# A change to a kernel

A Trainium2 kernel in Tile. Each change is traced through the code before it is run; then its result is given, and at the end why.

## The inputs

From the reference program:

~~~python
D_MODEL = 1024
BATCH = 1
SEQ = 256
DEPTH = 1
N_META = 16
D_SSD = D_MODEL
D_CONF = D_MODEL
D_MIX = D_SSD + D_CONF
SSD_HEADDIM = 64
SSD_HEADS = D_SSD // SSD_HEADDIM
SSD_GROUPS = 4
SSD_HPG = SSD_HEADS // SSD_GROUPS
SSD_STATE = 128
SSD_CONV = 4
SSD_CHUNK = 128
D_XBC = D_SSD + 2 * SSD_GROUPS * SSD_STATE
CONF_KERNEL = 31
D_IN = D_SSD + D_XBC + SSD_HEADS + 2 * D_CONF
PEER_HEADS = 8
PEER_NKEYS = 128
PEER_EXPERTS = PEER_NKEYS * PEER_NKEYS
PEER_DKEY = 256
PEER_TOPK = 16
PEER_BLOCK = 256
EPS = 1e-5
DEPTH_2 = 2
CHUNK = 64
Q_BLOCK = 128
N_MIXERS = 3
NEG_INF = -1e30
REL_BUCKETS = 32
REL_MAX_DIST = 128
REL_HEADS = 16
D_FF = 2816
A_HEADS = 8
A_HD = 64
A_VD = 2 * A_HD
B_HEADS = 16
B_Q_RANK = 256
B_KV_RANK = 256
B_VD = 64
IDX_HEADS = 8
IDX_DIM = 64
TOPK_MAX = 256
C_Q_HEADS = 16
C_KV_HEADS = 2
C_GROUP = C_Q_HEADS // C_KV_HEADS
C_HD = 64
WINDOW = 128
WINDOW_CHUNKS = -(-WINDOW // CHUNK)
C_BEHIND = WINDOW_CHUNKS * CHUNK
_drawn_inputs = setup_inputs
def setup_inputs(seed=0):
    out = dict(first_inputs(seed))
    for name, value in second_inputs(seed + 1).items():
        if name != "x":
            out[name + "_2"] = value
    return out
def setup_inputs(seed=0):
    import zlib
    import numpy as np
    out = dict(_drawn_inputs(seed))
    spreads = {}
    factors = {'ssd_D': 2.938, 'conf_ln_b': 2.92, 'b_q_norm_2': 8.0}
    for name, (base, spread) in spreads.items():
        noise = np.random.default_rng([zlib.crc32(name.encode()), seed]).standard_normal(out[name].shape)
        drawn = base * np.exp(spread * noise) if base else spread * noise
        out[name] = __import__('jax').numpy.asarray(drawn.astype(out[name].dtype))
    for name, factor in factors.items():
        out[name] = (out[name] * factor).astype(out[name].dtype)
    return out
~~~

## The kernel

This version passes the check below. Parts that the changes do not touch are left out, as marked.

~~~python
from contextlib import ExitStack, contextmanager
import numpy as np
import concourse.bass as bass
import concourse.tile as tile
from concourse import mybir
F32 = mybir.dt.float32
F32R = mybir.dt.float32r
I32 = mybir.dt.int32
U32 = mybir.dt.uint32
AF = mybir.ActivationFunctionType
ALU = mybir.AluOpType
AX = mybir.AxisListType
PSUM = bass.MemoryType.PSUM
DRAM = bass.MemoryType.DRAM
P = 128
D = 1024
KD = D // P
S = 256
M = 16
T = M + S
DFF = 2816
KF = DFF // P
NEG = -1e30
GONE = -3e38
TPC = 8
HALF = 4
RB = 3
HB = 5
CUT = 3
LAST = 4
N1 = 4
NPOOL = 7
CONV_LATER = 1200
SHARE_A = 0.7
R0 = 271
PITCH = 320
AT = 64
NPAD = 64
OPAD = 80
QPAD = 112
EPAD = 80
GPADS = (368, 496, 368, 496)
RW = 400
VEC = {}
NVEC = 0
def _vec(name, n):
    global NVEC
    VEC[name] = (NVEC, n)
    NVEC += n
# ... lines 50 to 56 left out
def _tiles(w):
    k, m = w.shape
    return w.reshape(k // P, P, m // P, P).transpose(2, 0, 1, 3).reshape(-1, P, P)
def _tiles_cut(w, at):
    t = _tiles(w)
    kt = w.shape[0] // P
    a = t[: CUT * kt].reshape(CUT, kt, P, P)
    return np.concatenate([a[:, :at].reshape(-1, P, P), a[:, at:].reshape(-1, P, P), t[CUT * kt :]], 0)
def _cols(v):
    return np.ascontiguousarray(v.reshape(-1, P).T)
def weight_tiles(a):
    w_in = a["w_in"][0]
    z, xbc, dt, ca, cg = (w_in[:, 0:1024], w_in[:, 1024:3072], w_in[:, 3072:3088], w_in[:, 3088:4112], w_in[:, 4112:])
    out = []
    def pairs(x, y):
        n = x.shape[1] // P
        tx, ty = _tiles(x), _tiles(y)
        return np.stack([tx.reshape(n, -1, P, P), ty.reshape(n, -1, P, P)], 1).reshape(-1, P, P)
    cp = pairs(ca, cg)
    out.append(cp[: 16 * N1])
    out.append(_tiles(xbc))
    pad = np.zeros((D, P), np.float32)
    pad[:, :16] = dt
# ... lines 80 to 90 left out
    for l in range(2):
# ... lines 92 to 113 left out
        out.append(_tiles(a["ffn2_wo_2"][l]))
    n = sum(len(o) for o in out)
    if n % TPC:
        out.append(np.zeros((-n % TPC, P, P), np.float32))
    al = np.concatenate(out, 0)
    return np.ascontiguousarray(al.reshape(-1, TPC, P, P).transpose(0, 2, 1, 3)).reshape(-1, P, TPC * P)
def vectors(a):
    v = np.zeros((P, NVEC), np.float32)
    def put(name, x):
        o, n = VEC[name]
        v[: x.shape[0], o : o + n] = x
# ... lines 125 to 141 left out
    put("qk0", np.tile(a["a_qk_norm_2"][0, 0], 2)[:, None])
    put("qk1", np.tile(a["a_qk_norm_2"][0, 1], 2)[:, None])
# ... lines 144 to 162 left out
def buckets():
    rel = np.arange(RW) - R0
    n = np.abs(rel)
    large = np.full(RW, 8)
    for lo in (12, 16, 23, 32, 46, 64, 91):
        large += n >= lo
    b = np.where(rel > 0, 16, 0) + np.where(n < 8, n, large)
    return (np.arange(32)[:, None] == b[None, :]).astype(np.float32)
def prepare(a):
    f = np.ascontiguousarray
    ht = np.concatenate([a["meta_tokens"], a["x"][0]], 0).T.reshape(KD, P, T).transpose(1, 0, 2)
    mt = a["meta_tokens_2"].T.reshape(KD, P, M).transpose(1, 0, 2)
    k1 = a["peer_sub_keys_1"][0].transpose(2, 0, 1)
    k2 = a["peer_sub_keys_2"][0].transpose(2, 0, 1)
    uv = a["b_w_uv_2"][0].transpose(1, 0, 2).reshape(2, P, 1024).transpose(1, 0, 2)
    return {
        "ht": f(ht), "mt2": f(mt), "wall": weight_tiles(a), "vecs": vectors(a), "cst": constants(),
        "hot": f(np.concatenate([buckets(), a["rel_bias_2"]], 1)), "keys": f(np.stack([k1, k2], 2)), "uv": f(uv),
    }
class Net:
    def __init__(self, tc, ctx, I, out, dump=None):
        self.tc, self.nc, self.I, self.out = tc, tc.nc, I, out
        self.dump = dump or (lambda name, ap: None)
        nc = self.nc
        self.per = ctx.enter_context(tc.tile_pool(name="per", bufs=1))
        self.wp = ctx.enter_context(tc.tile_pool(name="wp", bufs=1))
        self.tp = ctx.enter_context(tc.tile_pool(name="tp", bufs=1))
        self.dr = ctx.enter_context(tc.tile_pool(name="dr", bufs=1, space=DRAM))
        per = self.per
        self.vecs = per.tile([P, NVEC], F32, name="vecs")
        nc.sync.dma_start(out=self.vecs[:, :KD], in_=I["vecs"][:, :KD])
        self.cst = per.tile([P, 7 * P], F32, name="cst")
# ... lines 195 to 202 left out
        self.ones = per.tile([P, P], F32, name="ones")
        nc.vector.memset(self.ones, 1.0)
        self.eps = {}
        for e in (1e-5, 1e-6):
            t = per.tile([P, 1], F32, name="eps%d" % len(self.eps))
            nc.vector.memset(t, e)
            self.eps[e] = t
        warm = per.tile([P, 1], F32, name="warm")
        nc.scalar.activation(out=warm, in_=self.eps[1e-5], func=AF.Sqrt)
        self.h = per.tile([P, KD, T], F32, name="h")
        per.tile([P, 48], F32, name="upad")
        u = [per.tile([P, KD * PITCH], F32R, name=n) for n in ("uH", "uL")]
        per.tile([P, 80], F32, name="wpad")
# ... lines 216 to 223 left out
        self.turn = 0.0
        self.share = 0.0
        self.factor = None
        self.over = ExitStack()
        self.later = []
    def behind(self, eng):
        return self.tc.issue_after(next(i for i in reversed(self.nc.cur_bb.bb.instructions) if i.engine == eng.engine))
    def vec(self, name, i=0, n=1):
        o, _ = VEC[name]
        return self.vecs[:, o + i : o + i + n]
    def bank(self, tag="mm"):
        return self.ps.tile([P, 512], F32, name=tag, tag=tag, bufs=self.banks[tag])
    @contextmanager
    def psum(self, mm, ax, acc):
        with self.tc.tile_pool(name="ps", bufs=1, space=PSUM) as self.ps:
            self.banks = {"mm": mm, "ax": ax, "acc": acc}
            yield
    def t_(self, tag, bufs=2, n=T, dt=F32):
        return self.tp.tile([P, n], dt, name=tag, tag=tag, bufs=bufs)
    def _load(self, c):
        t = self.wp.tile([P, TPC, P], F32, name="raw", tag="raw", bufs=RB)
        self.nc.sync.dma_start(out=t.rearrange("p t m -> p (t m)"), in_=self.I["wall"][c])
        self.raw[c] = t
    def load_to(self, n):
        while self.loaded < min(n, self.nchunk):
            self._load(self.loaded)
            self.loaded += 1
    def _split(self, g):
        nc = self.nc
        w = self.raw[g // 2][:, (g % 2) * HALF : (g % 2) * HALF + HALF]
        H = self.wp.tile([P, HALF, P], F32R, name="wH", tag="wH", bufs=HB)
        L = self.wp.tile([P, HALF, P], F32R, name="wL", tag="wL", bufs=HB)
        nc.scalar.activation(out=H, in_=w, func=AF.Copy)
        self.turn += self.share
        eng = nc.vector
        if self.turn >= 1.0:
# ... lines 260 to 265 left out
    def wtile(self):
        g, i = divmod(self.pos, HALF)
        self.pos += 1
        self.load_to(g // 2 + RB)
        while self.split < min(g + HB - 1, 2 * self.nchunk) and self.split // 2 < self.loaded:
            self._split(self.split)
            self.split += 1
        self.hl.pop(g - 1, None)
        H, L = self.hl[g]
        return H[:, i], L[:, i]
    def mm3(self, ps, x, kt, a=0, b=None):
        mm = self.nc.tensor.matmul
        for k in range(a, kt if b is None else b):
            H, L = self.wtile()
            xH, xL = x(k)
            mm(ps, H, xH, start=(k == 0), stop=False)
            mm(ps, H, xL, start=False, stop=False)
            mm(ps, L, xH, start=False, stop=(k == kt - 1))
    def flush(self, all=False):
        todo, self.later = self.later, []
        for wait, f in todo:
            if wait and not all:
                self.later.append((wait - 1, f))
            else:
                f()
    def linear(self, mt, kt, x, n, evac, tags=("mm",)):
        for m in range(mt):
            ps = self.bank(tags[m % len(tags)])[:, :n]
            self.mm3(ps, x, kt)
            self.flush()
            evac(m, ps)
    def linear_cut(self, mt, kt, at, x, n, evac):
        ps = [self.bank()[:, :n] for _ in range(CUT)]
        for m in range(CUT):
            self.mm3(ps[m], x, kt, 0, at)
        for m in range(CUT):
            self.mm3(ps[m], x, kt, at, kt)
            evac(m, ps[m])
        self.linear(mt - CUT, kt, x, n, lambda m, p: evac(m + CUT, p))
    def pair(self, mt, kt, x, n, evac, second="mm"):
        for m in range(mt):
            a = self.bank()[:, :n]
            self.mm3(a, x, kt)
            b = self.bank(second)[:, :n]
            self.mm3(b, x, kt)
            self.flush()
            evac(m, a, b)
    def hilo(self, H, L, src, scale=1.0):
        nc = self.nc
        nc.scalar.activation(out=H, in_=src, func=AF.Copy, scale=scale)
        if isinstance(scale, float) and scale == 1.0:
            nc.vector.tensor_tensor(out=L, in0=src, in1=H.bitcast(F32), op=ALU.subtract)
        else:
            nc.vector.scalar_tensor_tensor(out=L, in0=src, scalar=scale, in1=H.bitcast(F32), op0=ALU.mult, op1=ALU.subtract)
    def root(self, out, src, scale, eps):
        self.nc.scalar.activation(out=out, in_=src, func=AF.Sqrt, scale=scale, bias=self.eps[eps][: src.shape[0]])
        self.nc.vector.reciprocal(out=out, in_=out)
    def head_sum(self, out, sel, sq, start, stop, wait=0):
        nc = self.nc
        n = sq.shape[-1]
        H, L = (self.bp.tile([P, n], F32R, name=t, bufs=2) for t in ("sqH", "sqL"))
        nc.scalar.activation(out=H, in_=sq, func=AF.Copy)
        nc.gpsimd.tensor_tensor(out=L, in0=sq, in1=H.bitcast(F32), op=ALU.subtract)
        def products():
            nc.tensor.matmul(out, sel, H, start=start, stop=False)
            nc.tensor.matmul(out, sel, L, start=False, stop=stop)
        self.later.append((wait, products))
    def u(self, a=0, b=T):
        if a == M and b == T:
            return lambda k: (self.vH[:, k], self.vL[:, k])
        return lambda k: (self.uH[:, k, a:b], self.uL[:, k, a:b])
    def norm_begin(self, wname, a=0, b=T):
        self.nw, self.na, self.nb = wname, a, b
        self.ssq = self.t_("ssq", 2)
    def norm_tile(self, d):
        nc, a, b = self.nc, self.na, self.nb
        src = self.h[:, d, a:b]
        self.hilo(*self.u(a, b)(d), src, self.vec(self.nw, d))
        if d == 0:
            nc.scalar.activation(out=self.ssq[:, a:b], in_=src, func=AF.Square)
        else:
            sq = self.t_("sq", 3)
            nc.scalar.activation(out=sq[:, a:b], in_=src, func=AF.Square)
            nc.gpsimd.tensor_tensor(out=self.ssq[:, a:b], in0=self.ssq[:, a:b], in1=sq[:, a:b], op=ALU.add)
    def norm_end(self, eps, r=None):
        a, b = self.na, self.nb
        ps = self.bank("ax")[:, : b - a]
        self.nc.tensor.matmul(ps, self.ones, self.ssq[:, a:b], start=True, stop=True)
        if r is None:
            r = self.t_("rstd", 2)
        self.root(r[:, a:b], ps, 1.0 / D, eps)
        return r
    def bias_scratch(self, pool):
        nc = self.nc
        row = self.dr.tile([16, RW], F32, name="brow")
        self.bdram = self.dr.tile([P, 16 * RW], F32, name="bdram")
        hot = pool.tile([P, RW + 16], F32, name="hot", tag="xa", bufs=2)
        nc.scalar.dma_start(out=hot[:32], in_=self.I["hot"])
        yield
        ps = self.bank("ax")
        nc.tensor.matmul(ps[:16, :RW], hot[:32, RW:], hot[:32, :RW], start=True, stop=True)
        vb = pool.tile([16, RW], F32, name="vb")
        nc.scalar.activation(out=vb, in_=ps[:16, :RW], func=AF.Copy)
        nc.scalar.dma_start(out=row, in_=vb)
        nc.scalar.dma_start(out=self.bdram, in_=bass.AP(tensor=row.tensor, offset=row.offset, ap=[[0, P], [1, 16 * RW]]))
    def bias_load(self, pool):
        nc = self.nc
        def view(n, q0, k, hs=slice(0, 16)):
            off = R0 - q0 + hs.start * RW
            return bass.AP(tensor=self.bdram.tensor, offset=self.bdram.offset + off, ap=[[16 * RW - 1, n], [RW, hs.stop - hs.start], [1, k]])
        self.b1 = pool.tile([P, 16, 144], F32, name="b1")
        self.b2 = pool.tile([P, 16, T], F32, name="b2")
        self.b0 = pool.tile([M, 16, M], F32, name="b0")
        def piece(m):
            if m >= 8:
                return
            hs = slice(2 * m, 2 * m + 2)
            with self.behind(nc.sync):
                if m == 0:
                    nc.sync.dma_start(out=self.b0, in_=view(M, 0, M))
                nc.sync.dma_start(out=self.b1[:, hs], in_=view(P, 16, 144, hs))
                nc.sync.dma_start(out=self.b2[:, hs], in_=view(P, 144, T, hs))
            nc.vector.memset(self.b1[0:64, hs, 80:144], NEG)
            nc.vector.memset(self.b2[0:64, hs, 208:272], NEG)
        return piece
    def mixer(self):
        nc = self.nc
        h = self.h
        with ExitStack() as ctx:
            self.share = 0.2
            self.norm_begin("norm_mix")
            for d in range(KD):
                self.norm_tile(d)
            pool = ctx.enter_context(self.tc.tile_pool(name="mx", bufs=1))
            cin = pool.tile([P, KD, 14 + T], F32, name="cin")
            nc.gpsimd.memset(cin[:, :, :14], 0.0)
            cy = pool.tile([P, KD, S], F32, name="cy")
            yH, yL = self.vH, self.vL
            xs = pool.tile([P, 16, T], F32, name="xs")
            sz = pool.tile([P, KD, S], F32, name="sz")
            NU = 2
            pool.tile([P, NPAD], F32, name="npad")
            nH = pool.tile([P, KD, PITCH], F32R, name="nH")[:, :, :T]
            nL = pool.tile([P, KD, PITCH], F32R, name="nL")[:, :, :T]
            un = lambda a=0, b=T: lambda k: (nH[:, k, a:b], nL[:, k, a:b])
            r = None
            def scaled():
                nonlocal r
                r = self.norm_end(1e-5)
                for d in range(KD):
                    t = self.t_("t", 2)
                    nc.vector.scalar_tensor_tensor(out=t, in0=h[:, d], scalar=self.vec("norm_mix", d), in1=r, op0=ALU.mult, op1=ALU.mult)
                    nc.scalar.activation(out=nH[:, d], in_=t, func=AF.Copy)
                    (nc.gpsimd if d % 2 else nc.vector).tensor_tensor(out=nL[:, d], in0=t, in1=nH[:, d].bitcast(F32), op=ALU.subtract)
            def conf0(m, a, b):
                if m == 0:
                    scaled()
                g = self.t_("g", 2)
                nc.vector.tensor_tensor(out=g, in0=b, in1=r, op=ALU.mult)
                nc.scalar.activation(out=g, in_=g, func=AF.Sigmoid)
                nc.vector.tensor_tensor(out=cin[:, m, 14:], in0=a, in1=r, op=ALU.mult)
                nc.gpsimd.tensor_tensor(out=cin[:, m, 14:], in0=cin[:, m, 14:], in1=g, op=ALU.mult)
            def conf(m, a, b):
                g = self.t_("g", 2)
                nc.scalar.activation(out=g, in_=b, func=AF.Sigmoid)
                nc.vector.tensor_tensor(out=cin[:, m, 14:], in0=a, in1=g, op=ALU.mult)
            NPE = 2
            cacc = {}
            def conv_pe(m):
                if m % 2 == 0:
                    cacc[m // 2] = self.bank("acc")
                ps = cacc[m // 2][:, m % 2 * S : m % 2 * S + S]
                for k in range(NPE):
                    dg = pool.tile([P, P], F32, name="dg", bufs=4)
                    nc.scalar.activation(out=dg, in_=self.ident, func=AF.Copy, scale=self.vec("cw_c", m * 31 + k))
                    nc.tensor.matmul(ps, dg, cin[:, m, k : k + S], start=(k == 0), stop=(k == NPE - 1))
            cp = {}
            def conv(ms):
                for k in range(NPE, 31):
                    for m in ms:
                        w = self.vec("cw_c", m * 31 + k)
                        src = cin[:, m, k : k + S]
                        acc = cacc[m // 2][:, m % 2 * S : m % 2 * S + S]
                        if k == NPE:
                            cp[m] = pool.tile([P, S], F32, name="cp", bufs=4)
                            nc.scalar.activation(out=cp[m], in_=src, func=AF.Identity, scale=w, bias=self.vec("cb_c", m))
                        elif k < NPE + NPOOL:
                            t2 = pool.tile([P, S], F32, name="t2", bufs=4)
                            nc.scalar.activation(out=t2, in_=src, func=AF.Copy, scale=w)
                            nc.gpsimd.tensor_tensor(out=cp[m], in0=cp[m], in1=t2, op=ALU.add)
                        else:
                            nc.vector.scalar_tensor_tensor(out=acc, in0=src, scalar=w, in1=acc, op0=ALU.mult, op1=ALU.add)
                for m in ms:
                    nc.vector.tensor_tensor(out=cy[:, m], in0=cacc[m // 2][:, m % 2 * S : m % 2 * S + S], in1=cp[m], op=ALU.add)
            def xbc(m, ps):
                acc = pool.tile([P, RW + 16], F32, name="xa", bufs=2)[:, :T]
                nc.scalar.activation(out=acc, in_=ps, func=AF.Identity, scale=self.vec("cw_x", 4 * m + 3), bias=self.vec("cb_x", m))
                for k in range(3):
                    n = 3 - k
                    nc.vector.scalar_tensor_tensor(out=acc[:, n:], in0=ps[:, : T - n], scalar=self.vec("cw_x", 4 * m + k), in1=acc[:, n:], op0=ALU.mult, op1=ALU.add)
                nc.scalar.activation(out=xs[:, m], in_=acc, func=AF.Silu)
            self.pair(NU, KD, self.u(), T, conf0)
            def conf1(m):
                self.pair(1, KD, un(), T, lambda _, a, b: conf(m, a, b))
                conv_pe(m)
            for m in range(NU):
                conv_pe(m)
            for m in range(NU, N1):
                conf1(m)
            with self.tc.high_priority(-CONV_LATER):
                for m in range(0, N1, 2):
                    conv((m, m + 1))
            self.share = SHARE_A
            self.linear(16, KD, un(), T, xbc)
            bs = self.bias_scratch(pool)
            next(bs)
            dt = pool.tile([16, T], F32, name="dt")
            dta = pool.tile([16, T], F32, name="dta")
            def dtf(m, ps):
                ab = pool.tile([16, T], F32, name="dab")
                nc.vector.tensor_scalar(out=dt, in0=ps[:16], scalar1=self.vec("dtb")[:16], scalar2=None, op0=ALU.add)
                nc.vector.scalar_tensor_tensor(out=ab, in0=dt, scalar=-1.0, in1=dt, op0=ALU.mult, op1=ALU.max)
                nc.scalar.activation(out=ab, in_=ab, func=AF.Exp, scale=-1.0)
                nc.scalar.activation(out=ab, in_=ab, func=AF.Ln, bias=1.0)
                nc.vector.scalar_tensor_tensor(out=dt, in0=dt, scalar=0.0, in1=ab, op0=ALU.max, op1=ALU.add)
                an = pool.tile([P, RW + 16], F32, name="an", tag="xa", bufs=2)[:16, :1]
                nc.scalar.activation(out=an, in_=self.vec("alog")[:16], func=AF.Exp)
                nc.vector.tensor_scalar(out=dta, in0=dt, scalar1=an, scalar2=-1.0, op0=ALU.mult, op1=ALU.mult)
            self.linear(1, KD, un(), T, dtf)
            def zf(m, ps):
                nc.scalar.activation(out=sz[:, m], in_=ps, func=AF.Copy)
            def z2(c):
                self.linear(2, KD, un(M, T), S, lambda m, ps: zf(m + 2 * c, ps))
            ys = pool.tile([P, KD, S], F32, name="ys")
            def gate(q):
                ds = range(4 * q, 4 * q + 4)
                for d in ds:
                    nc.vector.scalar_tensor_tensor(out=ys[:, d], in0=xs[:, d, M:], scalar=self.vec("ssd_D", d), in1=ys[:, d], op0=ALU.mult, op1=ALU.add)
                    nc.scalar.activation(out=sz[:, d], in_=sz[:, d], func=AF.Silu)
                    nc.gpsimd.tensor_tensor(out=ys[:, d], in0=ys[:, d], in1=sz[:, d], op=ALU.mult)
                ps = self.bank("ax")[:2, :S]
                for d in ds:
                    sq = self.t_("sq", 3)[:, :S]
                    nc.scalar.activation(out=sq, in_=ys[:, d], func=AF.Square)
                    i = d // 2 - 2 * q
                    nc.tensor.matmul(ps, self.band1[:, 15 - i : 17 - i], sq, start=(d == ds[0]), stop=(d == ds[-1]))
                rg = pool.tile([P, S], F32, name="rg", bufs=1)
                nc.gpsimd.memset(rg, 0.0)
                self.root(rg[:2], ps, 1.0 / 256, 1e-5)
                ps = self.bank("ax")
                for i in range(2):
                    nc.tensor.matmul(ps[:, i * S : i * S + S], self.ident[:, i : i + 1].to_broadcast([P, P]), rg, start=True, stop=True)
                for d in ds:
                    i = d // 2 - 2 * q
                    nc.vector.scalar_tensor_tensor(out=ys[:, d], in0=ys[:, d], scalar=self.vec("ssd_nw", d), in1=ps[:, i * S : i * S + S], op0=ALU.mult, op1=ALU.mult)
                    self.hilo(yH[:, d], yL[:, d], ys[:, d])
            with self.tc.tile_pool(name="sd", bufs=1) as sp:
                sd = self.ssd(sp, xs, dt, dta, ys)
                rest = [(conf1, m) for m in range(N1, 8)] + [(z2, c) for c in range(4)]
                for c, n in enumerate((2, 2, 1, 1, 0, 1, 1)):
                    next(sd, None)
                    if c == 3:
                        next(bs, None)
                    if c == 5:
                        gate(0)
                    for f, m in [rest.pop(0) for _ in range(n)]:
                        f(m)
                        if f is conf1 and m % 2:
                            with self.tc.high_priority(-CONV_LATER):
                                conv((m - 1, m))
                for _ in sd:
                    pass
                gate(1)
            pool = ctx.enter_context(self.tc.tile_pool(name="my", bufs=1))
            pool.tile([P, 64], F32, name="cpad")
            cH = pool.tile([P, KD, S], F32R, name="cH")
            cL = pool.tile([P, KD, S], F32R, name="cL")
            def layer_norm():
                mean = pool.tile([P, S], F32, name="mean")
# ... lines 545 to 549 left out
                for d in range(KD):
                    nc.vector.tensor_tensor(out=cy[:, d], in0=cy[:, d], in1=mean, op=ALU.subtract)
                    sq = self.t_("sq", 3)[:, :S]
                    nc.scalar.activation(out=sq, in_=cy[:, d], func=AF.Square)
                    nc.tensor.matmul(ps, self.ones, sq, start=(d == 0), stop=(d == KD - 1))
                rs = pool.tile([P, S], F32, name="rs")
                self.root(rs, ps, 1.0 / D, 1e-5)
                for d in range(KD):
# ... lines 558 to 560 left out
                    self.hilo(cH[:, d], cL[:, d], cy[:, d])
            self.dump("ys", ys)
            layer_norm()
            def add(m, ps):
                nc.vector.tensor_tensor(out=h[:, m, M:], in0=ps, in1=h[:, m, M:], op=ALU.add)
            self.linear_cut(8, KD, 4, lambda k: (yH[:, k], yL[:, k]), S, add)
            self.norm_begin("norm_ffn", M, T)
            def add2(m, ps):
                add(m, ps)
                self.norm_tile(m)
            self.linear(8, KD, lambda k: (cH[:, k], cL[:, k]), S, add2)
            self.dump("hA", h)
    def ssd(self, pool, xs, dt, dta, ys):
        nc = self.nc
        prev = pool.tile([P, 16, 64], F32, name="prev")
        span = ((0, M), (M, P), (M + P, P))
        V = {}
        def prep(c):
# ... lines 579 to 583 left out
            tk = pool.tile([P, 2, 16], F32, name="tk", bufs=3)
# ... lines 585 to 589 left out
            acs = pool.tile([P, 16], F32, name="acs", bufs=3)
            nc.vector.tensor_copy(out=acs[:L], in_=ps[:L, :16])
            wst = None
            if c < 2:
                wst = pool.tile([P, 16], F32, name="wst", bufs=2)
# ... lines 595 to 597 left out
            if c < 2:
# ... lines 599 to 601 left out
                bt = pool.tile([P, 4, P], F32, name="bt", bufs=2)
                nc.scalar.activation(out=bt[:L].rearrange("p g n -> p (g n)"), in_=ps[:L], func=AF.Copy)
            if c:
# ... lines 605 to 607 left out
                cb = pool.tile([P, 4, P], F32, name="cb", bufs=2)
                nc.vector.tensor_tensor(out=cb, in0=ps.rearrange("p (g l) -> p g l", l=P), in1=self.tri[:, None, :].to_broadcast([P, 4, P]), op=ALU.mult)
            V[c] = tk, acs, wst, bt, cb
        def front(c, q):
# ... lines 612 to 620 left out
            if c:
                xdt = pool.tile([P, 8, 64], F32, name="xdt", bufs=2)
                nc.vector.tensor_tensor(out=xdt, in0=v, in1=tk[:, 1, hs, None].to_broadcast([P, 8, 64]), op=ALU.mult)
            if c < 2:
                xst = pool.tile([P, 8, 64], F32, name="xst", bufs=2)
                nc.vector.tensor_tensor(out=xst[:L], in0=v, in1=wst[:L, hs, None].to_broadcast([L, 8, 64]), op=ALU.mult)
            if c:
                A = pool.tile([P, 8, P], F32, name="A", bufs=2)
                Mt = pool.tile([P, 8, P], F32, name="Mt", bufs=2)
# ... lines 630 to 639 left out
                if c < 2:
                    cd = pool.tile([P, 8], F32, name="cd", bufs=2)
# ... lines 642 to 651 left out
        def outp(c, q):
            a, L = span[c]
            xdt, xst, A, Mt, cd = V[c, q]
            ps = self.bank("acc")
            for i in range(4):
                for e in range(2):
                    hh = 2 * i + e
                    o = ps[64 * e : 64 * e + 64, i * P : (i + 1) * P]
                    nc.tensor.matmul(o, xdt[:, hh], Mt[:, hh], start=True, stop=False)
                    nc.tensor.matmul(o, prev[:, 8 * q + hh], A[:, hh], start=False, stop=True)
            nc.scalar.activation(out=ys[:, 4 * q : 4 * q + 4, a - M : a - M + L], in_=ps.rearrange("p (i l) -> p i l", l=P), func=AF.Copy)
        def state(c, q):
            L = span[c][1]
# ... lines 665 to 677 left out
        for q in range(2):
            front(0, q)
            state(0, q)
        yield
        prep(1)
        prep(2)
        front(1, 0)
        yield
        front(1, 1)
        outp(1, 0)
        state(1, 0)
        yield
        front(2, 0)
        outp(1, 1)
        state(1, 1)
        yield
        front(2, 1)
        yield
        outp(2, 0)
        yield
        outp(2, 1)
    def peer(self):
        nc = self.nc
        h = self.h
        NT = P
        with ExitStack() as ctx:
            pool = ctx.enter_context(self.tc.tile_pool(name="pr", bufs=1))
            buf = pool.tile([P, NT, S], F32, name="buf")
            hd_ = self.dr.tile([P, KD, S], F32, name="hd")
            sel = [self.t_("g", 2)[:, :S] for _ in range(2)]
            gsel = self.t_("ssq", 2)[:, :S]
            rows = lambda a, b: buf[:, a:b].rearrange("p a b -> p (a b)")
            sc = rows(112, 128).rearrange("p (t m k) -> p t m k", t=2, k=P)
            keys = rows(104, 112).rearrange("p (h w k) -> p h w k", w=2, k=P)
# ... lines 712 to 715 left out
            def carve(*shape):
                nonlocal at
                n = int(np.prod(shape))
                v = small[:, at : at + n]
                at += n
                if len(shape) == 1:
                    return v
                names = "abcd"[: len(shape)]
                return v.rearrange("p (%s) -> p %s" % (" ".join(names), " ".join(names)), **{c: k for c, k in zip(names[1:], shape[1:])})
            self.over.enter_context(self.psum(3, 1, 4))
            r = None
            def qf(m, ps):
                nonlocal r
                if r is None:
                    r = self.norm_end(1e-5)[:, M:]
                q = buf[:, 100 + m % 4]
                nc.vector.tensor_tensor(out=q, in0=ps, in1=r, op=ALU.mult)
                def scores():
                    p2 = self.bank("ax")
                    for tt in range(2):
                        nc.tensor.matmul(p2[:, tt * P : (tt + 1) * P], q[:, tt * P : (tt + 1) * P], keys[:, m // 2, m % 2], start=True, stop=True)
                    nc.scalar.activation(out=sc[:, :, m], in_=p2[:, :S].rearrange("p (t k) -> p t k", k=P), func=AF.Copy)
                self.later.append((0, scores))
            self.linear(16, KD, self.u(M), S, qf)
            nc.scalar.dma_start(out=hd_, in_=h[:, :, M:])
            for d in range(KD):
# ... lines 742 to 754 left out
            def top16(val, idx, src):
                nc.vector.max(out=val[:, :8], in_=src)
                nc.vector.max_index(out=idx[:, :8], in_max=val[:, :8], in_values=src)
                nc.vector.match_replace(out=src, in_to_replace=val[:, :8], in_values=src, imm_value=GONE)
                nc.vector.max(out=val[:, 8:], in_=src)
                nc.vector.max_index(out=idx[:, 8:], in_max=val[:, 8:], in_values=src)
            def route(tt):
                iu, tpu = ii.bitcast(U32), tpo.bitcast(U32)
                for hd in range(8):
                    for w in range(2):
                        top16(v[:, hd, w], iu[:, hd, w], sc[:, tt, 2 * hd + w])
                        yield
                nc.vector.tensor_copy(out=fi, in_=iu)
                nc.vector.tensor_scalar(out=fi[:, :, 0], in0=fi[:, :, 0], scalar1=128.0, scalar2=None, op0=ALU.mult)
                for dst, src in ((cand, v), (cidx, fi)):
                    o = 0
                    for r0, r1, n in ((0, 1, 16), (1, 2, 8), (2, 4, 5), (4, 8, 3), (8, 16, 1)):
# ... lines 772 to 776 left out
                        o += k * n
                    yield
                for hd in range(8):
                    top16(tv[:, hd], tpu[:, hd], cand[:, hd])
                    if hd % 2:
                        yield
                nc.vector.tensor_copy(out=tpf, in_=tpu)
                for q in range(8):
                    qs = slice(q, q + 1)
                    nc.vector.tensor_tensor(out=hot[:, q], in0=tpf[:, q, :, None].to_broadcast([P, 16, 54]), in1=self.iota[:, None, :54].to_broadcast([P, 16, 54]), op=ALU.is_equal)
                    nc.vector.tensor_tensor(out=hot[:, q], in0=hot[:, q], in1=cidx[:, q, None, :].to_broadcast([P, 16, 54]), op=ALU.mult)
                    yield
                    nc.vector.tensor_reduce(out=tpf[:, q], in_=hot[:, q], axis=AX.X, op=ALU.add)
                    yield
                nc.vector.tensor_tensor(out=fi[:, :, 0], in0=tv, in1=tv[:, :, 0:1].to_broadcast([P, 8, 16]), op=ALU.subtract)
                nc.scalar.activation(out=fi[:, :, 0], in_=fi[:, :, 0], func=AF.Exp)
# ... lines 793 to 803 left out
                nc.vector.tensor_copy(out=e[:, 128:256].rearrange("p (h j) -> p h j", j=16), in_=i2)
                yield
                ts = slice(tt * P, (tt + 1) * P)
                p2 = self.bank("ax")
# ... lines 808 to 812 left out
                nc.vector.tensor_copy(out=gsel[:, ts], in_=p2[:, 256:384])
                yield
            flat = h.rearrange("p d t -> p (d t)")
            oh = [flat[:, 1024 * i : 1024 * (i + 1)].rearrange("p (t w k) -> p t w k", w=2, k=P) for i in range(2)]
            def onehot(g):
                o = oh[g % 2]
                ts = slice(4 * g, 4 * g + 4)
                for i in range(2):
                    nc.vector.tensor_tensor(out=o[:, :, i], in0=self.iota[:, None, :].to_broadcast([P, 4, P]), in1=sel[i][:, ts, None].to_broadcast([P, 4, P]), op=ALU.is_equal)
                if g % 4 == 0:
                    nc.vector.tensor_tensor(out=o[:, :, 0], in0=o[:, :, 0], in1=gsel[:, ts, None].to_broadcast([P, 4, P]), op=ALU.mult)
                else:
                    for t in range(4):
                        nc.scalar.activation(out=o[:, t, 0], in_=o[:, t, 0], func=AF.Copy, scale=gsel[:, 4 * g + t : 4 * g + t + 1])
            def gates(g, R):
                o = oh[g % 2]
                ps = self.bank("acc").rearrange("p (i t) -> p i t", t=4)
                for t in range(4):
                    nc.tensor.matmul(ps[:, :, t], o[:, t, 1], o[:, t, 0], start=True, stop=True)
                ts = slice(4 * g, 4 * g + 4)
                nc.vector.tensor_tensor(out=buf[:, :R, ts], in0=ps[:, :R], in1=buf[:, :R, ts], op=ALU.mult)
                if R < NT:
                    nc.scalar.activation(out=buf[:, R:, ts], in_=ps[:, R:], func=AF.Copy)
# ... lines 836 to 839 left out
            def value(r, ps):
                n = 4 * done
                if n < S:
                    nc.scalar.activation(out=buf[:, r, n:], in_=ps[:, n:], func=AF.Gelu)
                if n:
                    t = self.t_("t", 2)
                    nc.scalar.activation(out=t[:, :n], in_=ps[:, :n], func=AF.Gelu)
                    (nc.gpsimd if r % 2 else nc.vector).tensor_tensor(out=buf[:, r, :n], in0=t[:, :n], in1=buf[:, r, :n], op=ALU.mult)
            self.share = 0.5
            for r_ in range(NT):
                self.linear(1, KD, self.u(M), S, lambda m, ps: value(r_, ps))
                pace += 1.5
                while pace >= 1:
                    pace -= 1
                    while work:
                        try:
                            next(work[0])
                            break
                        except StopIteration:
                            work.pop(0)
                if r_ >= 60:
                    assert not work
                    if pend >= 0 and done < S // 4:
                        gates(pend, r_ + 1)
                        done += 1
# ... lines 865 to 867 left out
            assert done == S // 4, done
            self.share = 0.0
            y = [self.bank("acc") for _ in range(4)]
            N0 = NT - LAST
            def act(r):
                i = r % LAST if r < N0 else LAST + r - N0
                t = self.uH[:, i, AT:], self.uL[:, i, AT:]
                self.hilo(*t, buf[:, r])
                acts[r] = t
            def add(r, d):
                H, L = self.wtile()
                o = y[d // 2][:, (d % 2) * S : (d % 2 + 1) * S]
                aH, aL = acts[r]
                for i, (a, b) in enumerate(((H, aH), (H, aL), (L, aH))):
                    nc.tensor.matmul(o, a, b, start=(r == 0 and d % 2 == 0 and i == 0), stop=(r == NT - 1 and i == 2), skip_group_check=True)
                return o
            acts = {}
            act(0)
            act(1)
            for r in range(N0):
                if r + 2 < N0:
                    act(r + 2)
                if N0 - 3 * LAST <= r < N0 and (N0 - r) % 3 == 0:
                    act(NT - (N0 - r) // 3)
                for d in range(KD):
                    add(r, d)
                if r == 4:
                    nc.scalar.dma_start(out=h[:, :, M:], in_=hd_)
                    nc.scalar.dma_start(out=h[:, :, :M], in_=self.I["mt2"])
                    w2 = pool.tile([P, KD], F32, name="w2")
# ... lines 898 to 903 left out
            def u(d):
                self.hilo(self.uH[:, d, M:T], self.uL[:, d, M:T], h[:, d, M:], w2[:, d : d + 1])
            for d in range(KD):
# ... lines 907 to 912 left out
                for t, scale in ((q[0], 1.0), (q[1], self.vec("norm_fin", d))):
                    sq = self.t_("sq", 3)[:, :S] if d else t
                    nc.scalar.activation(out=sq, in_=o, func=AF.Square, scale=scale)
                    if d:
                        nc.gpsimd.tensor_tensor(out=t, in0=t, in1=sq, op=ALU.add)
# ... lines 918 to 920 left out
            def factor():
# ... lines 922 to 930 left out
                nc.vector.tensor_tensor(out=rn[:, M:], in0=t, in1=r, op=ALU.mult)
                with self.tc.high_priority(-600):
                    for d in range(KD):
                        nc.vector.scalar_tensor_tensor(out=h[:, d, M:], in0=h[:, d, M:], scalar=self.vec("norm_fin", d), in1=r, op0=ALU.mult, op1=ALU.mult)
# ... lines 935 to 937 left out
    def ffn(self, nxt, final=False, lo=0, each=None, pad=GPADS[0]):
        nc = self.nc
        with self.tc.tile_pool(name="ff", bufs=1) as pool:
            n = T - lo
            w = 512 if n > S else S
            pool.tile([P, pad], F32, name="gpad")
            gH = pool.tile([P, KF, w], F32R, name="gH")[:, :, :n]
            gL = pool.tile([P, KF, w], F32R, name="gL")[:, :, :n]
# ... lines 946 to 963 left out
            def add(m, ps):
                nc.vector.scalar_tensor_tensor(out=self.h[:, m, lo:], in0=ps, scalar=0.5, in1=self.h[:, m, lo:], op0=ALU.mult, op1=ALU.add)
                if nxt:
                    self.norm_tile(m)
                if final:
                    nc.sync.dma_start(out=self.out[:, m], in_=self.h[:, m, M:])
            self.linear(8, KF, lambda k: (gH[:, k], gL[:, k]), n, add)
    def proj_out(self, oH, oL, nxt, lo=0):
        self.norm_begin(nxt, lo)
        def add(m, ps):
            self.nc.vector.tensor_tensor(out=self.h[:, m, lo:], in0=ps, in1=self.h[:, m, lo:], op=ALU.add)
            self.norm_tile(m)
        self.linear_cut(8, KD, 6, lambda k: (oH[:, k], oL[:, k]), T - lo, add)
    QT = ((0, M, M), (M, P, 144), (144, P, T))
    PIECES = ((0, 72), (72, 72), (144, P))
    def pieces(self, n):
        return [p for p in self.PIECES if p[0] < n]
    def token_root(self, pool, ps, nh, scale, mul):
        nc = self.nc
        ss = pool.tile([16, T], F32, name="ss", bufs=1)
        nc.vector.tensor_copy(out=ss[:nh], in_=ps)
        p2 = self.bank("ax")
        for g, (a, n, _) in enumerate(self.QT):
            nc.tensor.transpose(p2[:n, g * nh : (g + 1) * nh], ss[:nh, a : a + n], self.ident[:nh, :nh])
        rq = pool.tile([P, 3, nh], F32, name="rq", bufs=2)
# ... lines 989 to 995 left out
    def attn_a(self, nxt):
        nc = self.nc
        with ExitStack() as ctx:
            pool = ctx.enter_context(self.tc.tile_pool(name="aa", bufs=1))
            lm = pool.tile([P, 4], F32, name="lm")
# ... lines 1001 to 1007 left out
            nlam = pool.tile([P, 1], F32, name="nlam")
            nc.vector.tensor_tensor(out=nlam, in0=lm[:, 3:4], in1=lm[:, 2:3], op=ALU.subtract)
            nc.vector.tensor_scalar(out=nlam, in0=nlam, scalar1=-(0.8 - 0.6), scalar2=None, op0=ALU.add)
            w01 = pool.tile([P, 2], F32, name="w01")
            nc.vector.tensor_scalar(out=w01, in0=self.halfm, scalar1=self.vec("qk0"), scalar2=self.vec("qk1"), op0=ALU.mult, op1=ALU.mult)
            wsub = pool.tile([P, 1], F32, name="wsub")
            nc.vector.tensor_scalar(out=wsub, in0=self.vec("subln"), scalar1=0.8, scalar2=None, op0=ALU.mult)
            kz = pool.tile([P, 8, 2, T], F32, name="kz")
            qq = pool.tile([P, 8, T], F32, name="qq")
            vt = pool.tile([P, 3, 8, P], F32, name="vt")
            r = None
            pk = self.bank("acc")[:16, :T]
            def kf(m, ps):
                nonlocal r
                if r is None:
                    r = self.norm_end(1e-6)
                nc.vector.tensor_tensor(out=kz[:, m, 0], in0=ps, in1=r, op=ALU.mult)
                sq = self.t_("sq", 3)
                nc.scalar.activation(out=sq, in_=kz[:, m, 0], func=AF.Square)
                self.head_sum(pk, self.bands[:, 1, 14 - 2 * m : 30 - 2 * m], sq, m == 0, m == 7, 0)
            self.linear(8, KD, self.u(), T, kf)
            rk = pool.tile([P, T], F32, name="rk")
            nc.gpsimd.memset(rk, 0.0)
            self.later.append((0, lambda: self.root(rk[:16], pk, 1.0 / 64, 1e-6)))
            def kscale(m):
                p2 = self.bank("ax")[:, :T]
                for i in range(2):
                    nc.tensor.matmul(p2[64 * i : 64 * i + 64], self.ident[:, 2 * m + i : 2 * m + i + 1].to_broadcast([P, 64]), rk, start=True, stop=True)
                for i in (1, 0):
                    nc.vector.scalar_tensor_tensor(out=kz[:, m, i], in0=kz[:, m, 0], scalar=w01[:, i : i + 1], in1=p2, op0=ALU.mult, op1=ALU.mult)
            pq = self.bank("acc")[:16, :T]
            def qf(m, ps):
                if m:
                    kscale(m - 1)
                nc.vector.tensor_tensor(out=qq[:, m], in0=ps, in1=r, op=ALU.mult)
                sq = self.t_("sq", 3)
                nc.scalar.activation(out=sq, in_=qq[:, m], func=AF.Square)
                self.head_sum(pq, self.bands[:, 1, 14 - 2 * m : 30 - 2 * m], sq, m == 0, m == 7, 0)
            self.linear(8, KD, self.u(), T, qf)
            def vf(m, ps):
                t = self.t_("g", 2)
                nc.vector.tensor_tensor(out=t, in0=ps, in1=r, op=ALU.mult)
                p2 = self.bank("ax")
                for i, (ka, kn) in enumerate(self.PIECES):
                    nc.tensor.transpose(p2[:kn, i * P : (i + 1) * P], t[:, ka : ka + kn], self.ident)
                nc.scalar.activation(out=vt[:72, 0:2, m], in_=p2[:72, :256].rearrange("p (i e) -> p i e", e=P), func=AF.Copy)
                nc.scalar.activation(out=vt[:, 2, m], in_=p2[:, 256:384], func=AF.Copy)
# ... lines 1055 to 1057 left out
            pool.tile([P, OPAD], F32, name="opad")
            oH = pool.tile([P, 8, PITCH], F32R, name="oH")[:, :, :T]
            oL = pool.tile([P, 8, PITCH], F32R, name="oL")[:, :, :T]
            def tail(items):
                on = [pool.tile([P, 4, P], F32, name="on", bufs=4) for _ in items]
                so = pool.tile([P, 3, 4], F32, name="so", bufs=2)
# ... lines 1064 to 1078 left out
            def meta(h0):
                po[0] = self.bank()
                for i in range(4):
                    nc.tensor.matmul(po[0][:M, i * P : (i + 1) * P], pt0[:, h0 + i], vt[:M, 0, h0 + i], start=True, stop=True)
            po = {}
            def logits(g, hd):
                a, n, nk = self.QT[g]
                bt = self.b1 if g == 1 else self.b2
                lg = pool.tile([P, 2, T], F32, name="lg", bufs=4)
                for m in range(2):
                    ps = self.bank()
                    nc.tensor.matmul(ps[:, :nk], qq[:, hd, a : a + n], kz[:, hd, m, :nk], start=True, stop=True)
                    nc.vector.scalar_tensor_tensor(out=lg[:, m, :nk], in0=ps[:, :nk], scalar=rq[:, g, 2 * hd + m : 2 * hd + m + 1], in1=bt[:, 8 * m + hd, :nk], op0=ALU.mult, op1=ALU.add)
                return lg
            def attend(g, hd, lg):
# ... lines 1094 to 1097 left out
                st = pool.tile([P, 2, 2], F32, name="st", bufs=4)
# ... lines 1099 to 1108 left out
                pt = pool.tile([P, 3, P], F32, name="pt", bufs=2)
# ... lines 1110 to 1133 left out
    def meta_p(self, pool, qq, kz, rq, nlam):
        nc = self.nc
        ps = self.bank()
# ... lines 1137 to 1140 left out
        lg = pool.tile([M, 16, M], F32, name="lg0")
        st = pool.tile([M, 2, 16], F32, name="st0")
# ... lines 1143 to 1159 left out
        pt = pool.tile([M, 8, M], F32, name="pt0")
        nc.scalar.activation(out=pt.rearrange("p h k -> p (h k)"), in_=p2[:M, :128], func=AF.Copy)
        return pt
    def attn_b(self, nxt):
        nc = self.nc
        with ExitStack() as ctx:
            pool = ctx.enter_context(self.tc.tile_pool(name="ab", bufs=1))
            uv = pool.tile([P, 2048], F32, name="uv")
            nc.scalar.dma_start(out=uv, in_=self.I["uv"])
            ckv = pool.tile([P, 2, T], F32, name="ckv")
            cq = pool.tile([P, 2, T], F32, name="cq")
            pool.tile([P, QPAD], F32, name="qpad")
            qH = pool.tile([P, 2, PITCH], F32R, name="qH")[:, :, :T]
            qL = pool.tile([P, 2, PITCH], F32R, name="qL")[:, :, :T]
            kix = pool.tile([P, 2, T], F32, name="kix")
            wix = pool.tile([8, T], F32, name="wix")
            qi = pool.tile([P, 4, T], F32, name="qi")
            vt = pool.tile([P, 3, 1024], F32, name="vt")
            pool.tile([P, EPAD], F32, name="epad")
            oH = pool.tile([P, 8, S], F32R, name="oH")
            oL = pool.tile([P, 8, S], F32R, name="oL")
# ... lines 1181 to 1220 left out
            wt = pool.tile([P, 2, 8], F32, name="wt")
# ... lines 1222 to 1226 left out
            def qif(m, ps):
                nc.scalar.activation(out=qi[:, m], in_=ps, func=AF.Copy)
# ... lines 1229 to 1231 left out
            for g in (1, 2):
                a, n, nk = self.QT[g]
                sc = pool.tile([P, T], F32, name="sc", bufs=1)
# ... lines 1235 to 1244 left out
                wk = pool.tile([P, T], F32, name="wk", bufs=2)
                m8 = pool.tile([P, 8], F32, name="m8", bufs=2)
# ... lines 1247 to 1260 left out
            def query(hd):
                if hd % 8 == 0:
                    pqs[hd // 8] = self.bank("acc")[:8, :T]
                t = pool.tile([P, 2, T], F32, name="qa", bufs=10 + QS)
                qa[hd] = t
                sqs = []
                def qaf(m, ps):
                    nc.scalar.activation(out=t[:, m], in_=ps, func=AF.Copy, scale=self.vec("q_norm", m))
                    sq = self.t_("sq", 3)
                    nc.scalar.activation(out=sq, in_=ps, func=AF.Square)
                    sqs.append(sq)
# ... lines 1272 to 1275 left out
            QS = 2
# ... lines 1277 to 1284 left out
            def logits(g, hh, rq):
                a, n, nk = self.QT[g]
                bt = self.b1 if g == 1 else self.b2
                ps = self.bank()
                for k in range(2):
                    nc.tensor.matmul(ps[:, :nk], qa[hh][:, k, a : a + n], ckv[:, k, :nk], start=(k == 0), stop=(k == 1))
                lg = pool.tile([P, T], F32, name="lg", bufs=4)
                nc.vector.scalar_tensor_tensor(out=lg[:, :nk], in0=ps[:, :nk], scalar=rq[:, g, hh % 8 : hh % 8 + 1], in1=bt[:, hh, :nk], op0=ALU.mult, op1=ALU.add)
                return lg
            def attend(g, hh, lg, po):
# ... lines 1295 to 1297 left out
                st = pool.tile([P, 2], F32, name="st", bufs=6)
# ... lines 1299 to 1305 left out
                pt = pool.tile([P, 3, P], F32, name="pt", bufs=3)
# ... lines 1307 to 1335 left out
    def second(self):
        self.share = 0.0
        with self.tc.tile_pool(name="bp", bufs=1) as bp:
            self.bp = bp
            self.bands = bp.tile([P, 2, 32], F32R, name="bands")
# ... lines 1341 to 1356 left out
def first_weights():
    return 8 * 16 + 16 * 8 + 8 + 64 + 64 + 64 + 128 + 2 * 1024
def build(tc, I, out, dump=None, start=None, stop=None):
    with ExitStack() as ctx:
# ... lines 1361 to 1369 left out
        if start == "C":
            with net.psum(4, 2, 2), tc.tile_pool(name="bs", bufs=1) as bs:
# ... lines 1372 to 1389 left out
def kernel(**inputs):
    import concourse.bacc as _bacc
    from concourse.bass_utils import run_bass_kernel_spmd as _run
    data = prepare({k: np.asarray(v) for k, v in inputs.items()})
    nc = _bacc.Bacc("TRN2", target_bir_lowering=False, num_devices=1)
    arrays, aps = {}, {}
    for name, a in data.items():
        arrays[f"in_{name}_dram"] = a
        aps[name] = nc.dram_tensor(f"in_{name}_dram", a.shape, mybir.dt.from_np(a.dtype), kind="ExternalInput").ap()
    out = nc.dram_tensor("out_0_dram", (P, KD, S), F32, kind="ExternalOutput").ap()
# ... lines 1400 to 1405 left out
~~~

## The check

Each version is built for the chip and then run in the instruction-level simulator with its race detector on. The run must end, and the outputs must be finite and agree with the reference within bounds. A version can fail by a data race, a semaphore race, a deadlock, NaN or inf, wrong values, a read of memory that it has not written, or a refusal by the build. The simulator fills memory that was never written with NaN and refuses most reads of bytes that still belong to an earlier tile. Tile gives a tile its slot at its first write; tiles of one tag take their slots in the order in which the code first writes them, while other ready work may be reordered; a deadlock over slots is found when the kernel is built.

## Change 1, to the kernel above

~~~diff
--- before.py
+++ after.py
@@ -467,16 +467,17 @@
             self.pair(NU, KD, self.u(), T, conf0)
             def conf1(m):
                 self.pair(1, KD, un(), T, lambda _, a, b: conf(m, a, b))
-                conv_pe(m)
+                self.later.append((0, lambda: conv_pe(m)))
             for m in range(NU):
-                conv_pe(m)
+                self.later.append((0, lambda m=m: conv_pe(m)))
             for m in range(NU, N1):
                 conf1(m)
+            self.share = SHARE_A
+            self.linear(1, KD, un(), T, xbc)
             with self.tc.high_priority(-CONV_LATER):
                 for m in range(0, N1, 2):
                     conv((m, m + 1))
-            self.share = SHARE_A
-            self.linear(16, KD, un(), T, xbc)
+            self.linear(15, KD, un(), T, lambda m, ps: xbc(m + 1, ps))
             bs = self.bias_scratch(pool)
             next(bs)
             dt = pool.tile([16, T], F32, name="dt")
@@ -499,19 +500,22 @@
             ys = pool.tile([P, KD, S], F32, name="ys")
             def gate(q):
                 ds = range(4 * q, 4 * q + 4)
+                sqs = []
                 for d in ds:
                     nc.vector.scalar_tensor_tensor(out=ys[:, d], in0=xs[:, d, M:], scalar=self.vec("ssd_D", d), in1=ys[:, d], op0=ALU.mult, op1=ALU.add)
                     nc.scalar.activation(out=sz[:, d], in_=sz[:, d], func=AF.Silu)
                     nc.gpsimd.tensor_tensor(out=ys[:, d], in0=ys[:, d], in1=sz[:, d], op=ALU.mult)
+                    sqs.append(pool.tile([P, S], F32, name="t2", bufs=4))
+                    nc.scalar.activation(out=sqs[-1], in_=ys[:, d], func=AF.Square)
+                yield
                 ps = self.bank("ax")[:2, :S]
-                for d in ds:
-                    sq = self.t_("sq", 3)[:, :S]
-                    nc.scalar.activation(out=sq, in_=ys[:, d], func=AF.Square)
+                for d, sq in zip(ds, sqs):
                     i = d // 2 - 2 * q
                     nc.tensor.matmul(ps, self.band1[:, 15 - i : 17 - i], sq, start=(d == ds[0]), stop=(d == ds[-1]))
                 rg = pool.tile([P, S], F32, name="rg", bufs=1)
                 nc.gpsimd.memset(rg, 0.0)
                 self.root(rg[:2], ps, 1.0 / 256, 1e-5)
+                yield
                 ps = self.bank("ax")
                 for i in range(2):
                     nc.tensor.matmul(ps[:, i * S : i * S + S], self.ident[:, i : i + 1].to_broadcast([P, P]), rg, start=True, stop=True)
@@ -522,20 +526,34 @@
             with self.tc.tile_pool(name="sd", bufs=1) as sp:
                 sd = self.ssd(sp, xs, dt, dta, ys)
                 rest = [(conf1, m) for m in range(N1, 8)] + [(z2, c) for c in range(4)]
-                for c, n in enumerate((2, 2, 1, 1, 0, 1, 1)):
+                gs = [gate(0), gate(1)]
+                due = []
+                def run(n):
+                    for f, m in [rest.pop(0) for _ in range(n)]:
+                        f(m)
+                        for ms in due:
+                            with self.tc.high_priority(-CONV_LATER):
+                                conv(ms)
+                        due.clear()
+                        if f is conf1 and m % 2:
+                            due.append((m - 1, m))
+                run(1)
+                for c, n in enumerate((1, 2, 1, 1, 0, 1)):
                     next(sd, None)
                     if c == 3:
                         next(bs, None)
                     if c == 5:
-                        gate(0)
-                    for f, m in [rest.pop(0) for _ in range(n)]:
-                        f(m)
-                        if f is conf1 and m % 2:
-                            with self.tc.high_priority(-CONV_LATER):
-                                conv((m - 1, m))
+                        next(gs[0])
+                    run(n)
+                next(sd, None)
+                next(gs[0])
+                run(len(rest))
                 for _ in sd:
                     pass
-                gate(1)
+                next(gs[1])
+                next(gs[0], None)
+                next(gs[1])
+                next(gs[1], None)
             pool = ctx.enter_context(self.tc.tile_pool(name="my", bufs=1))
             pool.tile([P, 64], F32, name="cpad")
             cH = pool.tile([P, KD, S], F32R, name="cH")
~~~

### Trace

1. The hunks in order.
 - (a) `conv_pe(m)` in `conf1`, and for `m in range(NU)`, is now appended to `self.later`. Touches `acc` banks through `cacc`, tag `dg`, and `cin`.
 - (b) `self.share = SHARE_A` moves up. One `xbc` tile runs before the first two `conv` calls, and the other 15 after with `m + 1`. Touches `xs`, tag `xa`, and the weight order.
 - (c) `gate` becomes a generator with two yields. Its squares move from tag `sq` of `tp` to tag `t2` (bufs=4) of `pool`.
 - (d) The `sd` loop is rebuilt with `run`, `due` and `gs`. One `conf1` runs before the first `next(sd)`, and `conv` of a pair is delayed to after the next item.

2. Late binding of `m` in hunk (a). In `conf1` the lambda reads `m`, the parameter of that call, so each call has its own cell. In the `for m in range(NU)` loop the lambda carries `m=m`. Both bind the intended value.

3. When does each deferred `conv_pe` run? `pair` issues the products of a and b, then calls `self.flush()`, then `evac`. Entries have wait 0, so a single flush runs them all.
 - After `pair(NU, ...)`: later = [0, 1].
 - `conf1(2)`: the flush runs conv_pe(0), which takes `cacc[0]`, then conv_pe(1). `conf(2)` writes `cin[:, 2]`. Later = [2].
 - `conf1(3)`: the flush runs conv_pe(2), which takes `cacc[1]`. `conf(3)` follows. Later = [3].
 - `linear(1, ...)`: the flush runs conv_pe(3), then `xbc(0)`.
 - `conv((0, 1))` and `conv((2, 3))` come next and find `cacc[0]` and `cacc[1]` filled in both halves.
 Each conv_pe reads a `cin` slice whose evacuation was emitted earlier.

4. Hunk (b), indices and weights. `linear(1)` passes m=0. `linear(15)` passes 0..14, shifted to 1..15, so `xs[:, 0..15]` is covered once. Weights come from `self.pos`, in call order: conf 0..3, xbc 0..15, dt, conf 4..7, z 0..7. The old order was the same. No weight tile is exchanged. `self.share` only steers the engine choice in `_split` (partly left out), not values.

5. Hunk (d), the list. `rest` has 4 `conf1` and 4 `z2` items.
 - `run(1)`: conf1(4). Nothing is due, 4 is even. Later = [4].
 - c=0: first part of `sd`; conf1(5) flushes conv_pe(4), which takes `cacc[2]`. `due` is empty when looped, then gets (4, 5). Later = [5].
 - c=1: second part; conf1(6) flushes conv_pe(5), then `conv((4, 5))`, then due is cleared. conf1(7) flushes conv_pe(6), which takes `cacc[3]`; due = [(6, 7)]; later = [7].
 - c=2: third part, with outp(1,0); z2(0) flushes conv_pe(7) on its first tile, then `conv((6, 7))`.
 - c=3: z2(1). c=4: none. c=5: z2(2). Last, `run(len(rest))`: z2(3).
 The count is 1+1+2+1+1+0+1+1 = 8. No `later` or `due` entry is left.

6. Does sharing a bank destroy a half? conv_pe(6) and conv_pe(7) use the two halves of `cacc[3]`, and the first product of 7 has `start=(k == 0)`. By the Trainium skill's page on PSUM, such a start clears the written-bits of the whole bank and leaves the data. Group 6 has already ended with `stop`, so it has no further product that could overwrite. `conv` then changes the bank from VectorE, which ignores the bits. It is emitted after both groups, and Tile orders accesses to one bank. The halves survive.

7. Slots of `acc`: can the longer opening of `cacc[2]` and `cacc[3]` close a cycle? The number of banks in the mixer sits in `build`, left out, so take the tight case of 2. outp(1,0) at c=2 comes after `cacc[3]` in tag order and needs `cacc[2]` back, and `conv((4, 5))` that frees it is already emitted. Should `state` (left out) also take an `acc` bank, it would need either outp(1,0)'s bank or `cacc[3]` back, and only the latter waits for conv_pe(7) and `conv((6, 7))`, which are emitted later. Those read `cin[:, 6]` and `cin[:, 7]`, `ident`, `vecs`, and use tags `dg`, `cp`, `t2`. None of these comes from `ssd`. They are ready work, and ready work may pass a blocked instruction. No printed edge leads from conv back to `sd`.

8. Is `cp`, bufs=4, still enough? `conv((4, 5))` takes the third pair of tiles after two pairs that end in the writes to `cy`. They are freed by instructions emitted earlier. Unchanged in order, so it holds.

9. Tag `t2`: `conv` writes k = 3..8, six tiles for each m, each released by its GpSimd add. The last `conv` is emitted at c=2. gate(0) takes four `t2` tiles at c=5, so nothing of `conv` queues behind them. Four tiles fit four slots, and all stay held until the four products of stage 2. Beside the squares, those products need only an `ax` bank and `band1`. gate(1) takes its four after stage 2 of gate(0) was emitted. Would the Square block behind low-priority conv? It waits, but conv does not need the gate. Shape and dtype `[P, S]` F32 match, so the pool does not grow. The products read F32 written by ACT before them.

10. Are the gate's inputs complete? gate(0) stage 1 comes after the sixth `next(sd)`, which ran outp(2,0). Its `ys[:, 0:4]` had outp(1,0) at c=2 and outp(2,0) at c=5. `sz[:, 0..3]` came from z2(0) and z2(1) at c=2 and c=3. gate(1) stage 1 comes after the seventh `next(sd, None)`, which runs outp(2,1) and ends, and after z2(3), so `sz[:, 4..7]` and `ys[:, 4:8]` are written. The meta columns are not read: `xs[:, d, M:]` is used.

11. The stages. gate(0): `next` at c=5, `next` after the sd step, `next(gs[0], None)`. gate(1): `next`, `next`, `next(gs[1], None)`. Three resumes each finish two yields, so all eight `yH`/`yL` slices are written. `rg` has bufs=1: gate(1)'s memset comes in its stage 2, after the last reader of gate(0)'s `rg` in stage 3 was emitted. The locals `ps`, `rg`, `sqs`, `ds` live in each generator. `pool` inside `gate` is still "mx", since it is rebound to "my" only after the block.

12. Does writing `yH` (`self.vH`) overlap a reader? Only `pair(NU, ...)` used `self.u()`; later products read `un`, which is nH/nL. No `ax` bank is held across a yield in a way that needs later code: stage 2's bank is read by `root` before its yield.

13. `bs`: the first `next(bs)` still follows all of `xbc`, and the second is at c=3. Tag `xa` sees the xbc tiles, `hot`, then `an`, as before. Nothing new waits there.

14. Weighing. The riskiest access is the set of four squares in `t2` held across the outp(2,1) code. It closes because `conv((6, 7))`, the last other user, is emitted at c=2 and stage 2 frees the slots without it. The next is conv_pe(7), deferred past outp(1,0), closed by the independence in step 7, with `state` and `build` unseen. No fault was found, so the forecast is a pass.

Verdict before the run: it passes the check (chance of passing: 87 in 100).

### Result

The version passed the check. It also gave the right result on a Trainium2 chip.

## Why change 1 passed

A near version read memory that it had not written, or went out of bounds:

~~~text
RuntimeError: Attempt to read data for sbuf tensor sz_143 (id: 29) accessed memory that's uninitialized
~~~

From that version to this one:

~~~diff
--- before.py
+++ after.py
@@ -548,9 +548,9 @@
                 next(sd, None)
                 next(gs[0])
+                run(len(rest))
                 for _ in sd:
                     pass
                 next(gs[1])
                 next(gs[0], None)
-                run(len(rest))
                 next(gs[1])
                 next(gs[1], None)
~~~

It holds because every slice of `sz` is written before the gate reads it. `zf` writes `sz[:, m]` through `z2(c)`, which covers tiles 2c and 2c + 1, and stage 1 of `gate(q)` reads `sz[:, 4q..4q+3]` in the Silu line.

`run(1)` and the loop counts (1, 2, 1, 1, 0, 1) consume seven of the eight items of `rest`. z2(0) and z2(1) precede `gate(0)`, which first runs at c=5. z2(2) follows it in the same pass, and z2(3), which writes `sz[:, 6]` and `sz[:, 7]`, is left for `run(len(rest))`. That line stands before `next(gs[1])`, whose stage 1 reads tiles 4 to 7.

In the near version the same line stands after `next(gs[1])` and `next(gs[0], None)`, so the Silu on tiles 6 and 7 is written into the program ahead of z2(3). Tile derives its order from earlier accesses in the code, so no wait can hold a read for a write that comes later. The message names `sz_143` as uninitialized. The slice is not named; likely it is tile 6, the first one still unwritten. The deciding rule, that a read needs an earlier write, is printed in the check; the order comes from the code.

The trace in hindsight. The forecast was right. Step 10 decided it: it placed z2(3) before stage 1 of gate(1), which is just the order the near version breaks. Step 5's count, 1+1+2+1+1+0+1+1 = 8, recounts correctly.

Step 12 is false where it says "later products read `un`": `self.linear_cut` reads `yH` and `yL`, after the gate has written them, so its conclusion stands.

Step 14 named the `t2` squares as the riskiest access; the near run instead shows the place of `run(len(rest))`.

Step 7 rested on `build` and `state`, left out. The pass settles that no slot deadlock over `acc` arises in this build.

To carry over. When a stage is split into a generator and its producers sit in a work list, count the items consumed before each `next` and check that every slice the resumed stage reads has its writer emitted earlier.
